# A change to a kernel

A Trainium2 kernel in raw Bass. Each change is traced through the code before it is run; then its result is given, and at the end why.

## The inputs

From the reference program:

~~~python
D_MODEL = 1024
BATCH = 1
SEQ = 1024
DEPTH = 2
HEAD_DIM = 64
Q_HEADS = 8
KV_HEADS = 2
GROUP = Q_HEADS // KV_HEADS
ATTN_WIDTH = Q_HEADS * HEAD_DIM
KV_WIDTH = KV_HEADS * HEAD_DIM
WINDOW = 128
BLOCK = 128
POOL_WIDTH = D_MODEL - ATTN_WIDTH
POOL_WINDOWS = (2, 4, 8, 16)
POOL_GROUPS = len(POOL_WINDOWS)
POOL_GC = POOL_WIDTH // POOL_GROUPS
EVEN_IN = ATTN_WIDTH + 2 * KV_WIDTH + ATTN_WIDTH + POOL_WIDTH + POOL_WIDTH
EVEN_MIX = ATTN_WIDTH + POOL_WIDTH
CONV_WIDTH = D_MODEL
CONV_K = 31
ODD_IN = 3 * CONV_WIDTH
EPS = 1e-6
NEG = -1e30
N_EVEN = (DEPTH + 1) // 2
N_ODD = DEPTH // 2
DEPTH_2 = 1
N_META = 16
D_MIX = D_MODEL
D_ATTN = D_MIX // 2
N_ATTN_HEADS = D_ATTN // HEAD_DIM
D_CONV = D_MIX - D_ATTN
N_CONV_GROUPS = D_CONV // HEAD_DIM
CONV_WIDTH_2 = 3
D_FF = 4 * D_MODEL
Q_BLOCK = 128
EPS_2 = 1e-5
NEG_INF = -1e30
D_IN_PROJ = 3 * D_ATTN + N_ATTN_HEADS + 3 * D_CONV
_drawn_inputs = setup_inputs
def setup_inputs(seed=0):
    out = dict(first_inputs(seed))
    for name, value in second_inputs(seed + 1).items():
        if name != "x":
            out[name + "_2"] = value
    return out
def setup_inputs(seed=0):
    import zlib
    import numpy as np
    out = dict(_drawn_inputs(seed))
    spreads = {}
    factors = {'a_sinks': 3.003,
     'c_ln_b': 3.596,
     'norm_mix_g_2': 3.249,
     'out_norm_g_2': 40.784,
     'norm_mlp_g_2': 12.432,
     'final_norm_g_2': 19.163}
    for name, (base, spread) in spreads.items():
        noise = np.random.default_rng([zlib.crc32(name.encode()), seed]).standard_normal(out[name].shape)
        drawn = base * np.exp(spread * noise) if base else spread * noise
        out[name] = __import__('jax').numpy.asarray(drawn.astype(out[name].dtype))
    for name, factor in factors.items():
        out[name] = (out[name] * factor).astype(out[name].dtype)
    return out
~~~

## The kernel

This version passes the check below. Parts that the changes do not touch are left out, as marked.

~~~python
from contextlib import ExitStack
import concourse.bass as bass
from concourse import mybir
ALU = mybir.AluOpType
ACT = mybir.ActivationFunctionType
AX = mybir.AxisListType
F32 = mybir.dt.float32
F32R = mybir.dt.float32r
BF16 = mybir.dt.bfloat16
I32 = mybir.dt.int32
P = 128
S = 1024
D = 1024
KD = D // P
# ... lines 15 to 24 left out
TAPS = 31
# ... lines 26 to 40 left out
OUT0, IN1, OUT1, IN2 = "out0", "in1", "out1", "in2"
# ... lines 42 to 46 left out
WORDER = [C_IN0 + n for n in ORDER0]
P_OUT0 = (len(WORDER), len(WORDER) + KD)
WORDER += 2 * list(range(C_OUT0, C_IN1))
P_IN1A = len(WORDER)
# ... lines 51 to 62 left out
P_IN2A = len(WORDER)
# ... lines 64 to 113 left out
JOBS += [(OUT1, k, 0) for k in range(KD)]
JOBS += [(N_G, g, 1) for g in range(KD)]
JOBS += [(IN2, c, 0) for c in range(8)]
JOBS += [(OUT1, k, 1) for k in range(KD)]
JOBS += [(IN2, c, 0) for c in range(17, 21)]
JOBS += [(IN2, c, 1) for c in (*range(8), *range(17, 21))]
JOB = {job: n for n, job in enumerate(JOBS)}
SUM_AT = [[P_IN1A + n for n in range(8, 16)] + [P_IN1B + n for n in (0, 1, 2, 3, 3, 4, 5, 6, 7, 8, 8, 9)]
          + [P_GATEA + n for n in range(8)] + [P_IN1C, P_IN1C + 1],
          [P_IN1C + n for n in range(3, 6)] + [P_OUT1A + n for n in (0, 1, 2, 2, 3, 4, 5, 5, 6, 7)]
          + [P_GATEB + n for n in (0, 1, 2, 2, 3, 4, 5, 5, 6, 7)] + [P_IN2A + n for n in (0, 1, 2, 2, 3, 4, 5)]]
assert [len(at) for at in SUM_AT] == [TAPS - 1, TAPS - 1]
MOVED = 1 + [p >= P_GATEB + 7 for p in SUM_AT[1]].index(True)
# ... lines 127 to 130 left out
USE_MLP = USE0 + 18 + len(REST) + KD
X_IN0, X_OUT0, X_IN1, X_OUT1, X_IN2, X_MLP = 0, (8, 16), (24, 32), (40, 56), (48, 64), 72
G_PRE0, G_POST0, G_PRE1, G_POST1, G_DWB, G_LNG, G_LNB, G_MIX, G_OUTN, G_MLP = range(10)
NGAIN = 10
NW = 3
N_PRE0, N_MLP = range(2)
H_POST0, H_PRE1, H_LN, H_POST1, H_MIX = range(5)
# ... lines 138 to 145 stand in the diff
        self.sem = sem
        self.n = 0
    def by(self, ins):
        self.n += 1
        ins.then_inc(self.sem, 1)
        return self.n
def pieces(lo, hi):
# ... lines 153 to 156 left out
def build(nc, x, meta, weights, gains, taps, pool_w, pool_scale, conv_w, b_f, sinks, final_g, out):
    with ExitStack() as ctx:
# ... lines 159 to 169 left out
        X = fixed("X", [P, KD, S])
# ... lines 171 to 216 left out
        G1 = at("G1", [P, KD, TAPS - 1 + S], area)
        YG = at("YG", [P, KD, S], area + 33728)
# ... lines 219 to 221 left out
        TAPW = at("TAPW", [P, KD, TAPS], area + 74688)
        ONES = at("ONES", [P, P], o_dist)
        XMT = G1[0:META, 1, TAPS - 1:]
# ... lines 225 to 303 left out
        PS = ctx.enter_context(nc.psum_tensor("PS", [P, 8 * HALF], F32))
# ... lines 305 to 312 left out
        def bank(b, n=1):
            return PS[:, b * HALF:(b + n) * HALF]
# ... lines 315 to 326 left out
        x_hi = sem("x_hi")
        x_split = sem("x_split")
# ... lines 329 to 355 left out
        h_added = [sem("sq_added_a"), sem("sq_added_b")]
# ... lines 357 to 361 left out
        h_scaled = [sem("x_scaled_a"), sem("x_scaled_b")]
# ... lines 363 to 478 left out
        def w_low(*which):
            return P_END + W_LOWS.index(which) + 1
        def x_high(*which):
            return X_MLP + HIGHS.index(which) + 1
        def x_low(*which):
            return X_MLP + LOWS.index(which) + 1
# ... lines 485 to 493 left out
        def made2(c, q):
            return len(PRODUCTS) + 7 * c + order_at(c).index(q) + 1
        def accumulated(c, q):
            return USE_MLP + 4 * c + next(i for i, qs in enumerate(paired_at(c)) if q in qs) + 1
        def acc(j, q):
            n = next(i for i, qs in enumerate(PAIRED) if q in qs)
            half = PAIRED[n].index(q)
# ... lines 501 to 530 left out
        def tokens(h):
            return slice(h * HALF, (h + 1) * HALF)
        def conv_out(h):
            return slice(0, HALF) if h == 0 else slice(TAPS - 1 + HALF, TAPS - 1 + S)
        def taps_of(h):
            return [*range(1, TAPS), 0] if h == 0 else list(range(TAPS))
# ... lines 537 to 541 left out
            n = JOB[job]
            eng.wait_ge(bank_free[n % 4], n // 4 + 1)
        def freed_by(ins, job):
            ins.then_inc(bank_free[JOB[job] % 4], 1)
        def tap_acc(q):
            return SSUMH[1] if q == 0 else SQH[:, 1, 0, :]
        def tap_buffer(h, i, q):
            moved = h == 1 and i >= MOVED
# ... lines 550 to 557 stand in the diff
            return bank((6, 4)[c % 2] if c < 8 else 6)[:, 0:LB]
        def slot_queries(eng, h):
            c, e = divmod(h, 2)
            own, other = slice(HD * e, HD * (e + 1)), slice(HD * (1 - e), HD * (2 - e))
            eng.wait_ge(kq_lo, 2 * c + 2)
            eng.dma_start(QQ[e][own, :].bitcast(F32), QH2[own, :].bitcast(F32)).then_inc(slot_in[e], 16)
            eng.dma_start(QQ[e][other, :].bitcast(F32), QH2[own, :].bitcast(F32)).then_inc(slot_in[e], 16)
# ... lines 565 to 567 left out
        def _(sp):
# ... lines 569 to 575 left out
            def keep_x(k):
                if k == 0:
                    sp.wait_ge(x_split, X_IN2[1] + KD)
                sp.dma_start(XD[:, k, :], X[:, k, :]).then_inc(x_kept, 16)
# ... lines 580 to 624 left out
            for p in range(1, P_IN2B + 6):
                load(p)
                if 6 <= p < 10:
                    sp.wait_ge(squared, KD)
                    sp.wait_ge(x_split, X_IN0 + KD)
                    sp.dma_start(XD0[:, 2 * p - 12:2 * p - 10, :], X[:, 2 * p - 12:2 * p - 10, :]).then_inc(x_kept, 16)
                k = p - P_OUT0[0] - 3
                if 0 <= k < KD:
# ... lines 633 to 635 left out
                    sp.dma_start(X[:, k, :], XD0[:, k, :]).then_inc(x_back, 16)
# ... lines 637 to 659 left out
            sp.dma_start(X[:, 0:4, :], XD[:, 0:4, :]).then_inc(x_back, 16)
            sp.dma_start(X[:, 4:8, :], XD[:, 4:8, :]).then_inc(x_back, 16)
# ... lines 662 to 684 left out
            sp.wait_ge(t_sum, SUMS.index((3, 3)) + 1)
# ... lines 686 to 697 left out
            def load_op(gr, r):
                if gr >= 1:
                    sp.wait_ge(a_hi, highs_done(TILES.index((gr - 1, r)), 0))
# ... lines 701 to 709 left out
            def load_h(m):
# ... lines 711 to 717 left out
                sp.dma_start(HT[t][:], HKEPT[:, 2 * j + e, tokens(half)]).then_inc(x_in[t], 16)
# ... lines 719 to 766 left out
        def _(pool):
# ... lines 768 to 830 left out
            def add_tap(h, i, q):
                pool.wait_ge(tap_product, 2 * TAPS * h + 2 * i + q + 1)
# ... lines 833 to 858 left out
            def sums(n):
# ... lines 860 to 862 left out
                if n == 1:
                    pool.wait_ge(x_kept, 16 * (4 + 2 * KD))
                    pool.wait_ge(t_sum, SUMS.index((3, 3)) + 1)
# ... lines 866 to 875 left out
            def low_sums(n):
                for i in range(2):
                    pool.wait_ge(ws_hi, 4 * n + 2 * i + 2)
                    two = slice(2 * i, 2 * i + 2)
# ... lines 880 to 940 left out
            def sums_v(i):
# ... lines 942 to 962 left out
                for h in range(2):
                    two = slice(2 * h, 2 * h + 2)
                    pool.wait_ge(ws_hi, 4 * NP + 2 * i + h + 1)
                    g.tensor_tensor(VSL[e][:, two], VS[e][:, two], VSH[e][:, two].bitcast(F32),
# ... lines 967 to 989 left out
        def _(pe):
# ... lines 991 to 1006 left out
            def chunk(p, x_ready, meta=False, hooks=None):
# ... lines 1008 to 1012 left out
                for k in range(KD):
                    for hook in (hooks or {}).get(k, ()):
                        hook()
                    pe.wait_ge(x_split, x_ready + k + 1)
# ... lines 1017 to 1025 left out
            def half_job(p, job, x_ready=None, hooks=()):
# ... lines 1027 to 1029 left out
                if n >= 4:
                    wait_freed(pe, JOBS[n - 4])
                for k in range(KD):
                    for at_k, hook in hooks:
                        if at_k == k:
                            hook()
                    if x_ready is not None:
                        pe.wait_ge(x_split, x_ready + k + 1)
                    m = three(ring(job), WH[:, u, k * P:(k + 1) * P], WL[:, u, k * P:(k + 1) * P],
                              XH[:, k, tokens(h)], XL[:, k, tokens(h)], k == 0, k == KD - 1, ((0, HALF),))
                m.then_inc(half_full, 1)
            def front_job(p, job, before, x_ready=None, hooks=()):
                u = p % NW
                pe.wait_ge(w_ready, p + 1)
                wait_freed(pe, JOBS[JOB[job] - 4])
                if before is not None:
                    wait_freed(pe, before)
                parts = ((ring(job)[:, 0:LA], 0, LA), (beyond(job[1]), LA, LA + LB))
                for k in range(KD):
                    for at_k, hook in hooks:
                        if at_k == k:
                            hook()
                    if x_ready is not None:
                        pe.wait_ge(x_split, x_ready + k + 1)
                    for dst, a, b in parts:
                        m = three(dst, WH[:, u, k * P:(k + 1) * P], WL[:, u, k * P:(k + 1) * P],
                                  XHM[:, k, a:b], XLM[:, k, a:b], k == 0, k == KD - 1, ((0, b - a),))
                m.then_inc(half_full, 1)
            def key_job(p, job, before, hooks=()):
                u = p % NW
                pe.wait_ge(w_ready, p + 1)
                wait_freed(pe, JOBS[JOB[job] - 4])
                for dst, a, b in ((ring(job)[:, 0:LA], 0, LA), (beyond(job[1]), LA, LA + LB)):
                    if a == LA:
                        wait_freed(pe, before)
                    for k in range(KD):
                        for at_k, hook in hooks:
                            if at_k == k + (KD if a else 0):
                                hook()
                        m = three(dst, WH[:, u, k * P:(k + 1) * P], WL[:, u, k * P:(k + 1) * P],
                                  XHM[:, k, a:b], XLM[:, k, a:b], k == 0, k == KD - 1, ((0, b - a),))
                m.then_inc(half_full, 1)
            def norm_sum(n, ssum=SSUM):
                pe.wait_ge(consts, 7)
                pe.wait_ge(sq_added, (KD - 1) * (n + 1))
                for b in range(NB):
                    m = nc.tensor.matmul(bank(6)[0:8, 0:P], COLSEL[:, 7 - b:15 - b], ssum[:, b * P:(b + 1) * P],
                                         start=b == 0, stop=b == NB - 1, skip_group_check=True)
                m.then_inc(n_sum, 1)
# ... lines 1079 to 1084 left out
            def half_sum(h, e):
                pe.wait_ge(h_added[h], (KD - 1) * (e + 1))
                for b in range(4):
                    m = nc.tensor.matmul(bank(4 + h)[0:8, 0:P], COLSEL[:, 7 - b:15 - b], SSUMH[h][:, b * P:(b + 1) * P],
                                         start=b == 0, stop=b == 3, skip_group_check=True)
                m.then_inc(h_sum[h], 1)
            def half_wide(h, e):
                pe.wait_ge(h_inv[h], e + 1)
                for b in range(4):
                    m = nc.tensor.matmul(bank(4 + h)[:, b * P:(b + 1) * P], ROWSEL[:, b, :], RTH[h][:],
                                         start=True, stop=True, skip_group_check=True)
                m.then_inc(h_wide[h], 1)
            def block0():
# ... lines 1098 to 1105 left out
                def pool_mix(g):
                    if g == 0:
                        pe.wait_ge(evacuated, USE0 + 18)
                    elif g == 1:
                        pe.wait_ge(s0_max, UNITS0)
                    elif g == 2:
# ... lines 1112 to 1192 left out
            def mean1(h):
                for c in range(KD):
                    if c in SUM_GROUPS:
                        pe.wait_ge(group_ready, 2 * h + SUM_GROUPS.index(c) + 1)
                    else:
                        pe.wait_ge(cf_ready[h], CONV_GROUPS[h].index(6 if (h, c) == (1, 0) else c) + 1)
# ... lines 1199 to 1207 left out
            def out0():
# ... lines 1209 to 1211 left out
                for k in range(KD):
                    hooks = {0: ((4, lambda: half_sum(0, H_POST0)),), 4: ((5, lambda: half_sum(0, H_PRE1)),)}.get(k, ())
                    half_job(P_OUT0[1] + k, (OUT0, k, 1), X_OUT0[1] if k == 0 else None, hooks)
                    if k == 0:
                        half_wide(0, H_POST0)
                    if k == 4:
                        half_wide(0, H_PRE1)
            def in1():
                for i in range(2 * KD):
                    hooks = {0: ((4, lambda: half_sum(1, H_POST0)),),
                             4: ((5, lambda: half_sum(1, H_PRE1)),)}.get(i, ())
                    half_job(P_IN1A + i, ((N_B, N_A)[i % 2], GLU_ORDER[i // 2], 0), X_IN1[0] if i == 0 else None, hooks)
                    if i == 0:
                        half_wide(1, H_POST0)
                    if i == 4:
                        half_wide(1, H_PRE1)
                for i in range(10):
                    half_job(P_IN1B + i, ((N_B, N_A)[i % 2], GLU_ORDER[i // 2], 1), X_IN1[1] if i == 0 else None)
                for k in range(KD):
                    half_job(P_GATEA + k, (N_G, k, 0))
                mean1(0)
                for i in range(6):
                    hooks = {2: ((7, lambda: half_sum(0, H_LN)),), 3: ((5, lambda: half_wide(0, H_LN)),)}.get(i, ())
                    half_job(P_IN1C + i, ((N_A, N_B)[LAST_GLU[i][1]], LAST_GLU[i][0], 1), None, hooks)
            def out1_in2():
# ... lines 1237 to 1244 stand in the diff
                    hooks = ((1, lambda: half_sum(1, H_LN)), (5, lambda: half_wide(1, H_LN))) if c == 7 else ()
                    front_job(P_IN2A + c, (IN2, c, 0), (IN2, c - 2, 0) if c >= 2 else None,
                              X_IN2[0] if c == 0 else None, hooks)
                    if c == 4:
                        mean1(1)
                for k in range(KD):
                    half_job(P_OUT1B + k, (OUT1, k, 1), X_OUT1[1] if k == 0 else None)
                for c in range(4):
                    hooks = {0: ((6, lambda: half_sum(1, H_POST1)),), 3: ((KD + 1, lambda: half_sum(1, H_MIX)),)}.get(c, ())
                    key_job(P_KA + c, (IN2, 17 + c, 0), (IN2, 16 + c if c else 6, 0), hooks)
                    if c == 0:
                        half_wide(1, H_POST1)
                half_wide(1, H_MIX)
                for i, c in enumerate((*range(8), *range(17, 21))):
                    half_job(P_IN2B + i, (IN2, c, 1), X_IN2[1] if i == 0 else None)
# ... lines 1260 to 1394 left out
            def product(n, q):
# ... lines 1396 to 1404 left out
                elif q == 2:
                    if n < 2:
                        pe.wait_ge(evacuated, USE_MLP)
                    else:
                        pe.wait_ge(ff_copied, COPIES.index((n, 1)) + 1)
# ... lines 1410 to 1442 left out
                for k in range(4):
                    if n == 0:
                        if q == 1:
                            pe.wait_ge(x_split, x_low(0, k))
                        elif q == 2:
                            pe.wait_ge(x_split, x_low(0, 4 + k))
                        elif q == 5:
                            pe.wait_ge(x_split, x_low(1, k))
                        elif q in (4, 6, 7):
                            pe.wait_ge(x_split, x_low({6: 2, 7: 3, 4: 4}[q], k // 2))
# ... lines 1453 to 1467 left out
            def product_v(c, q):
# ... lines 1469 to 1471 left out
                if c % FG == 0:
                    pe.wait_ge(a_split, lows_done(TILES.index((gr, r))))
# ... lines 1474 to 1551 left out
        def _(act):
# ... lines 1553 to 1560 left out
            def half_hi(h, k, src):
                nc.scalar.activation(XH[:, k, tokens(h)], src, ACT.Copy).then_inc(x_hi, 1)
            def half_square(h, e, k, src):
                if k == 0 and e > 0:
                    act.wait_ge(h_added[h], (KD - 1) * e)
                if k >= 3:
                    act.wait_ge(h_added[h], (KD - 1) * e + k - 2)
                dst = bank(SQ_BANK[h, e]) if k == 0 else SQH[:, h, k % 2, :]
                nc.scalar.activation(dst, src, ACT.Square).then_inc(h_squared[h], 1)
            def half_root(h, e):
                act.wait_ge(h_sum[h], e + 1)
                nc.scalar.activation(RTH[h][:], bank(4 + h)[0:8, 0:P], ACT.Sqrt, scale=1.0 / D,
                                     bias=EPS[0:8, 1:2] if e == H_MIX else EPS[0:8, 0:1]).then_inc(h_root[h], 1)
# ... lines 1574 to 1584 left out
            for k in range(KD):
                hi(k, X[:, k, :], G_PRE0)
            for k in range(KD):
                square(N_PRE0, k, X[:, k, :])
# ... lines 1589 to 1619 left out
            for h in range(2):
                for k in range(KD):
# ... lines 1622 to 1628 left out
                    half_hi(h, k, P0[:, GA0 + k if k < 4 else GB0 + k - 4, tokens(h)])
            def half_out(h, stage, e, k):
                job = (stage, k, h)
                wait_full(act, job)
                half_square(h, e, k, ring(job))
                freed_by(nc.scalar.copy(YG[:, k, tokens(h)], ring(job)), job)
            def new_squares(h, e, ks):
                for k in ks:
                    act.wait_ge(h_new[h], KD * (e == H_MIX) + k + 1)
                    half_square(h, e, k, X[:, k, tokens(h)])
# ... lines 1639 to 1645 stand in the diff
                    h, n = divmod(made[0], 2 * TAPS)
                    i, q = divmod(n, 2)
                    if SUM_AT[h][max(i, 1) - 1] > p + 4 - h:
                        return
                    c, j = SUM_GROUPS[q], taps_of(h)[i]
                    tap, col = TAPW[:, c, j:j + 1], G1[:, c, h * HALF + j:(h + 1) * HALF + j]
                    if i == 0:
                        wait_freed(act, (N_A, c, h))
                        if h == 0:
                            act.wait_ge(taps_in, 16)
                            act.wait_ge(h_new[1], KD)
                            act.wait_ge(h_sum[1], H_PRE1 + 1)
                        else:
                            act.wait_ge(group_ready, q + 1)
                        nc.scalar.activation(tap_acc(q), col, ACT.Identity, scale=tap,
                                             bias=GAINS[:, G_DWB, c:c + 1]).then_inc(tap_product, 1)
                    else:
                        if h == 1 and i == MOVED:
                            act.wait_ge(h_new[0], KD + 4)
                        if i >= 3 and not (h == 1 and MOVED <= i < MOVED + 2):
                            act.wait_ge(tap_sum[q], summed_in(h, i - 2))
                        nc.scalar.activation(tap_buffer(h, i, q), col, ACT.Copy, scale=tap).then_inc(tap_product, 1)
                    made[0] += 1
            def sigmoid_b(h, i):
                job = (N_B, GLU_ORDER[i], h)
                wait_full(act, job)
                freed_by(nc.scalar.activation(G1[:, GLU_ORDER[i], TAPS - 1 + h * HALF:TAPS - 1 + (h + 1) * HALF], ring(job),
                                              ACT.Sigmoid), job)
            act.wait_ge(x_split, X_OUT0[1] + KD)
            for k in range(KD):
                half_out(0, OUT0, H_POST0, k)
# ... lines 1677 to 1690 left out
            half_root(0, H_POST0)
            half_out(1, OUT0, H_POST0, 0)
            half_out(1, OUT0, H_POST0, 1)
            new_squares(0, H_PRE1, range(4))
            half_out(1, OUT0, H_POST0, 2)
            new_squares(0, H_PRE1, range(4, KD))
            half_out(1, OUT0, H_POST0, 3)
            half_root(0, H_PRE1)
            half_out(1, OUT0, H_POST0, 4)
            scaled_hi(0, H_PRE1, range(4))
            half_out(1, OUT0, H_POST0, 5)
            scaled_hi(0, H_PRE1, range(4, KD))
            half_out(1, OUT0, H_POST0, 6)
            half_out(1, OUT0, H_POST0, 7)
            half_root(1, H_POST0)
            sigmoid_b(0, 0)
            new_squares(1, H_PRE1, range(4))
            sigmoid_b(0, 1)
# ... lines 1709 to 1714 stand in the diff
            tap_products(P_IN1A + 6)
            for i in range(4, KD):
                sigmoid_b(0, i)
                tap_products(P_IN1A + 2 * i)
            def silu_gate(h, g):
                job = (N_G, g, h)
                wait_full(act, job)
                freed_by(nc.scalar.activation(YG[:, g, tokens(h)], ring(job), ACT.Silu), job)
# ... lines 1723 to 1726 left out
            def gated_hi(h, between=()):
                for k in range(KD + 1):
                    if k >= 2:
                        act.wait_ge(y1_ready[h], k)
                        half_hi(h, k - 1, bank(GATED_BANKS[h][(k - 1) % 2]))
                    if k < KD:
                        act.wait_ge(cn_ready[h], k + 1)
                        if k >= 2:
                            act.wait_ge(x_split, X_OUT1[h] + k - 1)
                        nc.scalar.activation(bank(GATED_BANKS[h][k % 2]), G1[:, k, conv_out(h)], ACT.Silu,
                                             bias=GAINS[:, G_LNB, k:k + 1]).then_inc(cn_silu[h], 1)
                    if k == 1:
                        act.wait_ge(y1_ready[h], 1)
                        half_hi(h, 0, bank(GATED_BANKS[h][0]))
# ... lines 1741 to 1743 left out
            for i in range(5):
                sigmoid_b(1, i)
                tap_products(P_IN1B + 2 * i)
            act.wait_ge(x_split, X_IN1[1] + KD)
            for g in range(KD):
                silu_gate(0, g)
                tap_products(P_GATEA + g)
# ... lines 1751 to 1753 left out
            tap_products(P_IN1C)
            sigmoid_b(1, 6)
            tap_products(P_IN1C + 1)
            sigmoid_b(1, 7)
            half_root(0, H_LN)
            tap_products(P_IN1C + 2)
            gated_hi(0, ((1, lambda: tap_products(P_IN1C + 3)), (3, lambda: tap_products(P_IN1C + 4)),
                         (6, lambda: tap_products(P_IN1C + 5))))
            def gate_b(g):
# ... lines 1763 to 1765 left out
                tap_products(P_GATEB + g)
            for k in range(KD):
                half_out(0, OUT1, H_POST1, k)
                tap_products(P_OUT1A + k)
            half_root(0, H_POST1)
            gate_b(0)
            new_squares(0, H_MIX, range(4))
            gate_b(1)
            gate_b(2)
            new_squares(0, H_MIX, range(4, KD))
            gate_b(3)
            half_root(0, H_MIX)
            gate_b(4)
            scaled_hi(0, H_MIX, range(4))
            gate_b(5)
            scaled_hi(0, H_MIX, range(4, KD))
            gate_b(6)
            gate_b(7)
            tap_products(P_IN2A)
            def front_copy(c, dst):
                job = (IN2, c, 0)
                wait_full(act, job)
                nc.scalar.copy(dst[:, 0:LA], ring(job)[:, 0:LA])
                freed_by(nc.scalar.copy(dst[:, LA:LA + LB], beyond(c)), job)
            def back_copy(c, dst):
                job = (IN2, c, 1)
                wait_full(act, job)
                freed_by(nc.scalar.copy(dst[:, LA + LB:L], ring(job)), job)
# ... lines 1794 to 1853 left out
            def keys_hi(c):
# ... lines 1855 to 1858 left out
                else:
                    wait_freed(act, (IN2, 20, 1))
# ... lines 1861 to 1930 left out
            def gained_hi(k):
                act.wait_ge(t_sum, SUMS.index((1, k)) + 1)
                nc.scalar.activation(TH[1][:, k, :], TS[1][:, k, :], ACT.Copy).then_inc(x_hi, 1)
            for i, k in enumerate(OUT2):
                act.wait_ge(evacuated, USE[C_OUT2 + i] + 1)
                act.dma_start(HKEPT[:, k, :], X[:, k, :]).then_inc(x_kept, 16)
# ... lines 1937 to 1940 left out
                nc.scalar.activation(bank(4, 2) if i else RB[:], X[:, k, :], ACT.Square).then_inc(squared, 1)
                if k < 4:
                    act.wait_ge(x_split, x_low(0, k))
# ... lines 1944 to 1949 left out
            def sums_hi(i):
                for part in range(2):
                    act.wait_ge(t_sum, SUMS.index((i, 2 * part + 1)) + 1)
                    two = slice(2 * part, 2 * part + 2)
                    nc.scalar.activation(TH[i][:, two, :], TS[i][:, two, :], ACT.Copy).then_inc(x_hi, 1)
            def weights_hi(n):
                if n == 1:
                    act.wait_ge(x_split, x_low(0, KD - 1))
# ... lines 1958 to 1972 left out
            def square_kept(n, t):
# ... lines 1974 to 1976 left out
                if t != R12:
                    act.wait_ge(squared, KD * (N_MLP + 1) + SQUARED.index((n, t)) + 1)
# ... lines 1979 to 1995 left out
            def sums_v_hi(i):
                for h in range(2):
                    two = slice(2 * h, 2 * h + 2)
                    act.wait_ge(ff_sum, S_OUT + 4 * i + 2 * h + 2)
                    nc.scalar.activation(VSH[i % 2][:, two], VS[i % 2][:, two], ACT.Copy).then_inc(ws_hi, 1)
# ... lines 2001 to 2047 left out
        def _(dve):
            def then(ins):
                dve.wait_ge(step.sem, step.by(ins))
            def lo(x_ready, k, src, gain):
                dve.wait_ge(x_hi, x_ready + k + 1)
                v.scalar_tensor_tensor(out=XL[:, k, :], in0=src, scalar=GAINS[:, gain, k:k + 1], in1=XH[:, k, :].bitcast(F32),
                                       op0=ALU.mult, op1=ALU.subtract).then_inc(x_split, 1)
            def half_lo(h, x_ready, k, src):
                dve.wait_ge(x_hi, x_ready[h] + k + 1)
                v.tensor_tensor(XL[:, k, tokens(h)], src, XH[:, k, tokens(h)].bitcast(F32),
                                ALU.subtract).then_inc(x_split, 1)
            def half_add(h, e, k):
                dve.wait_ge(h_squared[h], KD * e + k + 1)
                if k >= 2:
                    dve.wait_ge(h_added[h], (KD - 1) * e + k - 1)
                so_far = bank(SQ_BANK[h, e])
                v.tensor_tensor(so_far if k < KD - 1 else SSUMH[h], so_far, SQH[:, h, k % 2, :],
                                ALU.add).then_inc(h_added[h], 1)
            def half_inverse(h, e):
                dve.wait_ge(h_root[h], e + 1)
                v.reciprocal(RTH[h][:], RTH[h][:]).then_inc(h_inv[h], 1)
# ... lines 2069 to 2087 left out
            for b in range(NB):
                dve.wait_ge(psum_full, b + 1)
                v.tensor_copy(X[:, :, b * P:(b + 1) * P], slot(b).rearrange("p (k t) -> p k t", k=KD)).then_inc(evacuated, 1)
# ... lines 2091 to 2191 left out
            for h in range(2):
                for k in range(KD):
# ... lines 2194 to 2197 left out
                    half_lo(h, X_OUT0, k, P0[:, GA0 + k if k < 4 else GB0 + k - 4, tokens(h)])
            then(v.memset(G1[:, :, 0:TAPS - 1], 0.0))
            then(v.memset(ONES[:], 1.0))
            def add_output(h, stage, e, gain, ks, beside=None):
                if stage == OUT0:
                    dve.wait_ge(x_back, 16 * KD)
                for k in ks:
                    if k == 0:
                        dve.wait_ge(h_wide[h], e + 1)
                    wait_freed(dve, (stage, k, h))
                    y, x_ = YG[:, k, tokens(h)], X[:, k, tokens(h)]
                    scaled = bank(ADD_BANK[h, e]) if (h, e) in ADD_BANK else y
                    if k >= 1:
                        dve.wait_ge(h_new[h], KD * (e == H_POST1) + k)
                    n = step.by(v.scalar_tensor_tensor(out=scaled, in0=y, scalar=GAINS[:, gain, k:k + 1],
                                                       in1=bank(4 + h), op0=ALU.mult, op1=ALU.mult))
                    if beside is not None:
                        beside(k)
                    dve.wait_ge(step.sem, n)
                    v.tensor_tensor(x_, x_, scaled, ALU.add).then_inc(h_new[h], 1)
                    if k >= 3:
                        half_add(h, e + 1, k - 2)
            def scaled_lo(h, e, x_ready, gain, ks):
                n = KD * (e == H_MIX)
                for k in ks:
                    if k == 0:
                        dve.wait_ge(h_wide[h], e + 1)
                        dve.wait_ge(h_new[h], n + KD)
# ... lines 2226 to 2236 stand in the diff
                wait_freed(dve, (N_B, g, h))
                dst = G1[:, g, TAPS - 1 + h * HALF:TAPS - 1 + (h + 1) * HALF]
                freed_by(v.tensor_tensor(dst, ring((N_A, g, h)), dst, ALU.mult), (N_A, g, h))
            summed, closed = {}, {}
            def tap(h, g, i, b):
                j = taps_of(h)[i]
                src, weight = G1[:, g, h * HALF + j:(h + 1) * HALF + j], TAPW[:, g, j:j + 1]
                if i == 0:
                    wait_freed(dve, (N_A, g, h))
                    dve.wait_ge(x_split, X_IN1[1] + KD)
                    if b in closed:
                        dve.wait_ge(*closed[b])
                    ins = v.tensor_scalar(bank(b), src, weight, GAINS[:, G_DWB, g:g + 1], ALU.mult, ALU.add)
                else:
                    was, n = summed[h, g]
                    dve.wait_ge(step.sem, n)
                    last = i == TAPS - 1
                    ins = v.scalar_tensor_tensor(out=src if last else bank(b), in0=src, scalar=weight, in1=bank(was),
                                                 op0=ALU.mult, op1=ALU.add)
                if i < TAPS - 1:
                    summed[h, g] = b, step.by(ins)
                else:
                    ins.then_inc(cf_ready[h], 1)
                    closed[b] = (cf_ready[h], CONV_GROUPS[h].index(g) + 1)
            def conv(h, g, first, end):
                for i in range(first, end):
                    tap(h, g, i, 7)
            def pair(h, g, g2, later, glus):
                for i in range(TAPS + later):
                    if i in glus:
                        glu(*glus[i])
                    if i < TAPS:
                        tap(h, g, i, 7)
                    if i >= later:
                        tap(h, g2, i - later, 6)
            def split(h, g):
                sums, n = (7, 6), {}
                for i in range(TAPS - 1):
# ... lines 2275 to 2284 left out
                j = taps_of(h)[TAPS - 1]
# ... lines 2286 to 2290 left out
                closed[7] = closed[6] = (cf_ready[h], CONV_GROUPS[h].index(g) + 1)
            def mids(h, between=None):
                dve.wait_ge(mu_sum, h + 1)
                for k in range(KD):
                    if k == 6 and between is not None:
# ... lines 2296 to 2299 left out
                    if k >= 2:
                        half_add(h, H_LN, k - 1)
                half_add(h, H_LN, KD - 1)
            def normed(h, between=()):
                dve.wait_ge(h_wide[h], H_LN + 1)
                dve.wait_ge(cf_mid[h], KD)
                for k in range(KD + 2):
# ... lines 2307 to 2310 left out
                    if 1 <= k <= KD:
# ... lines 2312 to 2314 left out
                        v.tensor_tensor(y, y, YG[:, k - 1, tokens(h)], ALU.mult).then_inc(y1_ready[h], 1)
                    if k >= 2:
                        dve.wait_ge(y1_ready[h], k - 1)
                        half_lo(h, X_OUT1, k - 2, bank(GATED_BANKS[h][(k - 2) % 2]))
# ... lines 2319 to 2321 left out
            for k in range(1, KD):
                half_add(0, H_POST0, k)
# ... lines 2324 to 2336 left out
            half_inverse(0, H_POST0)
            add_output(0, OUT0, H_POST0, G_POST0, range(4))
            half_add(1, H_POST0, 1)
            add_output(0, OUT0, H_POST0, G_POST0, range(4, KD))
            half_add(0, H_PRE1, 6)
            half_add(0, H_PRE1, 7)
            half_add(1, H_POST0, 2)
            half_inverse(0, H_PRE1)
            half_add(1, H_POST0, 3)
            half_add(1, H_POST0, 4)
            scaled_lo(0, H_PRE1, X_IN1, G_PRE1, range(5))
            half_add(1, H_POST0, 5)
            scaled_lo(0, H_PRE1, X_IN1, G_PRE1, range(5, KD + 1))
            half_add(1, H_POST0, 6)
            half_add(1, H_POST0, 7)
            half_inverse(1, H_POST0)
            dve.wait_ge(taps_in, 16)
            add_output(1, OUT0, H_POST0, G_POST0, range(4))
            glu(0, 0)
            add_output(1, OUT0, H_POST0, G_POST0, range(4, KD))
            half_add(1, H_PRE1, 6)
            half_add(1, H_PRE1, 7)
            glu(0, 1)
            half_inverse(1, H_PRE1)
            scaled_lo(1, H_PRE1, X_IN1, G_PRE1, range(4))
            glu(0, 2)
            scaled_lo(1, H_PRE1, X_IN1, G_PRE1, range(4, KD + 1))
            pair(0, 0, 1, 3, {2: (0, 3), 8: (0, 4), 17: (0, 5), 26: (0, 6), 33: (0, 7)})
            pair(0, 2, 3, 0, {9: (1, 0), 18: (1, 1), 28: (1, 2)})
            pair(0, 6, 7, 0, {4: (1, 3), 13: (1, 4)})
            split(1, 0)
            conv(1, 1, 0, 3)
            mids(0)
            conv(1, 1, 3, 8)
# ... lines 2371 to 2410 stand in the diff
                wait_full(dve, job)
# ... lines 2412 to 2424 stand in the diff
            normed(1, ((5, lambda: front_product(3)),))
            for k in range(1, KD):
                half_add(1, H_POST1, k)
            half_inverse(1, H_POST1)
            add_output(1, OUT1, H_POST1, G_POST1, range(KD))
            half_add(1, H_MIX, 6)
            half_add(1, H_MIX, 7)
            half_inverse(1, H_MIX)
            wait_freed(dve, (IN2, 20, 0))
            scaled_lo(1, H_MIX, X_IN2, G_MIX, range(KD + 1))
            def take_long(c, dst, add=None):
# ... lines 2436 to 2438 left out
                if add is None:
# ... lines 2440 to 2445 left out
            for c in range(4):
                job = (IN2, 2 * c + 1, 1)
                wait_full(dve, job)
                wait_freed(dve, (IN2, 2 * c, 1))
                freed_by(v.tensor_tensor(CU[:, c, LA + LB:L], ring(job), CU[:, c, LA + LB:L], ALU.mult), job)
            for c in range(4):
                t = T2[0][:, 0:S]
                if c == 0:
                    wait_freed(dve, (IN2, 7, 1))
# ... lines 2455 to 2479 left out
            for c in range(4):
# ... lines 2481 to 2483 left out
                elif c == 1:
                    dve.wait_ge(cum_kept, 32)
                elif c >= 2:
# ... lines 2487 to 2496 left out
            def max_part(h, i):
                dve.wait_ge(m2_full, NB * h + i + 1)
                w = min(META + P * (i + 1), S)
                if i == 0:
                    if h >= 1:
                        dve.wait_ge(m2_turned, h)
                    then(v.tensor_reduce(SMALL[:, 28:29], bank(6)[:, w:w + META], AX.X, ALU.max))
                v.tensor_reduce(SMALL[:, 20 + i:21 + i], bank(max_bank(h, i), 2)[:, 0:w], AX.X, ALU.max).then_inc(m2_part, 1)
# ... lines 2505 to 2597 left out
            def gained(k):
                dve.wait_ge(x_gained, k + 1)
                v.tensor_tensor(TS[1][:, k, :], X[:, k, HALF:], X[:, k, 0:HALF], ALU.subtract).then_inc(t_sum, 1)
            def gained_lo(k):
                dve.wait_ge(x_hi, x_high(1, k))
                v.tensor_tensor(TL[1][:, k, :], TS[1][:, k, :], TH[1][:, k, :].bitcast(F32),
                                ALU.subtract).then_inc(x_split, 1)
            def operand_lo(k):
# ... lines 2606 to 2608 left out
                v.scalar_tensor_tensor(out=dst, in0=src, scalar=GAINS[:, G_MLP, k:k + 1], in1=high.bitcast(F32),
                                       op0=ALU.mult, op1=ALU.subtract).then_inc(x_split, 1)
            def third(k):
                v.scalar_tensor_tensor(out=TS[3][:, k, :], in0=X[:, k + 4, HALF:], scalar=GAINS[:, G_MLP, k + 4:k + 5],
                                       in1=X[:, k, HALF:], op0=ALU.mult, op1=ALU.subtract).then_inc(t_sum, 1)
            def second(k):
                dve.wait_ge(t_sum, SUMS.index((3, k)) + 1)
                v.tensor_tensor(TS[2][:, k, :], TS[3][:, k, :], X[:, k, 0:HALF], ALU.add).then_inc(t_sum, 1)
            def fourth(k):
                dve.wait_ge(t_sum, SUMS.index((2, k)) + 1)
                dve.wait_ge(x_split, x_low(0, k + 4))
# ... lines 2620 to 2628 left out
            def sums_lo(i):
                for part in range(2):
                    two = slice(2 * part, 2 * part + 2)
                    dve.wait_ge(x_hi, x_high(i, part))
                    dve.wait_ge(t_sum, len(SUMS) if i != 3 else SUMS.index((2, 3)) + 1)
                    v.tensor_tensor(TL[i][:, two, :], TS[i][:, two, :], TH[i][:, two, :].bitcast(F32),
                                    ALU.subtract).then_inc(x_split, 1)
            for i, k in enumerate(OUT2):
# ... lines 2637 to 2640 left out
                v.tensor_tensor(X[:, k, :], X[:, k, :], slot(use), ALU.add).then_inc(evacuated, 1)
# ... lines 2642 to 2664 left out
            def take_product(n, t):
# ... lines 2666 to 2671 left out
                if t == U2:
                    made(6)
                    dve.wait_ge(ff_copied, COPIES.index((n, 1)) + 1)
# ... lines 2675 to 2685 left out
                elif t == C11:
                    dve.wait_ge(ff_copied, COPIES.index((n, 2)) + 1)
# ... lines 2688 to 2709 left out
            def sums_out(n):
                r11, r12, r21, r22 = (rows_of(n, q) for q in range(4))
                dve.wait_ge(squared, KD * (N_MLP + 1) + SQUARED.index((n, R12)) + 1)
# ... lines 2713 to 2869 left out
~~~

## The check

Each version is built for the chip and then run in the instruction-level simulator with its race detector on. The run must end, and the outputs must be finite and agree with the reference within bounds. A version can fail by a data race, a semaphore race, a deadlock, NaN or inf, wrong values, a read of memory that it has not written, or a refusal by the build. The simulator fills memory that was never written with NaN and refuses most reads of bytes that still belong to an earlier tile.

## Change 1, to the kernel above

~~~diff
--- before.py
+++ after.py
@@ -138,8 +138,8 @@
 LA = LB = 264
 SQ_BANK = {(0, H_POST0): 6, (0, H_PRE1): 6, (0, H_LN): 6, (0, H_POST1): 5, (0, H_MIX): 5,
            (1, H_POST0): 5, (1, H_PRE1): 6, (1, H_LN): 7, (1, H_POST1): 7, (1, H_MIX): 7}
-ADD_BANK = {(0, H_POST0): 7, (1, H_POST0): 7, (1, H_POST1): 4}
-SCALED_BANKS = {(0, H_PRE1): (6, 7), (1, H_PRE1): (6, 7), (1, H_MIX): (6, 7)}
+ADD_BANK = {(0, H_POST0): 7, (1, H_POST0): 7, (0, H_POST1): 6, (1, H_POST1): 4}
+SCALED_BANKS = {(0, H_PRE1): (6, 7), (1, H_PRE1): (6, 7), (0, H_MIX): (5, 6), (1, H_MIX): (6, 7)}
 GATED_BANKS = ((5, 6), (6, 7))
 class Signal:
     def __init__(self, sem):
@@ -550,8 +550,6 @@
             return YG[:, 2 * q + i % 2 + (0 if moved else 4), tokens(0 if moved else 1)]
         def summed_in(h, i):
             return (TAPS - 2) * h + i
-        def scaled_to(h, e, k):
-            return YG[:, 6 + k % 2, tokens(0)] if (h, e) == (0, H_MIX) else bank(SCALED_BANKS[h, e][k % 2])
         def max_bank(h, i):
             return 4 if h < 2 and i % 2 == 1 else 6
         def beyond(c):
@@ -1237,8 +1235,8 @@
                 for k in range(KD):
                     half_job(P_OUT1A + k, (OUT1, k, 0), X_OUT1[0] if k == 0 else None)
                 for k in range(KD):
-                    hooks = {0: ((6, lambda: half_sum(0, H_POST1)),), 1: ((2, lambda: half_wide(0, H_POST1)),),
-                             5: ((0, lambda: half_sum(0, H_MIX)), (6, lambda: half_wide(0, H_MIX)))}.get(k, ())
+                    hooks = {0: ((4, lambda: half_sum(0, H_POST1)),), 1: ((1, lambda: half_wide(0, H_POST1)),),
+                             5: ((1, lambda: half_sum(0, H_MIX)), (5, lambda: half_wide(0, H_MIX)))}.get(k, ())
                     half_job(P_GATEB + k, (N_G, k, 1), None, hooks)
                 pe.wait_ge(m_split, 1)
                 for c in range(8):
@@ -1639,7 +1637,7 @@
             def scaled_hi(h, e, ks):
                 for k in ks:
                     act.wait_ge(h_scaled[h], KD * (e == H_MIX) + k + 1)
-                    half_hi(h, k, scaled_to(h, e, k))
+                    half_hi(h, k, bank(SCALED_BANKS[h, e][k % 2]))
             made = [0]
             def tap_products(p):
                 while made[0] < 4 * TAPS:
@@ -1709,6 +1707,7 @@
             new_squares(1, H_PRE1, range(4, KD))
             half_root(1, H_PRE1)
             sigmoid_b(0, 2)
+            tap_products(P_IN1A + 4)
             scaled_hi(1, H_PRE1, range(4))
             sigmoid_b(0, 3)
             scaled_hi(1, H_PRE1, range(4, KD))
@@ -2226,11 +2225,11 @@
                     if k < KD:
                         if k >= 2:
                             dve.wait_ge(x_split, x_ready[h] + k - 1)
-                        v.scalar_tensor_tensor(out=scaled_to(h, e, k), in0=X[:, k, tokens(h)],
+                        v.scalar_tensor_tensor(out=bank(SCALED_BANKS[h, e][k % 2]), in0=X[:, k, tokens(h)],
                                                scalar=GAINS[:, gain, k:k + 1], in1=bank(4 + h), op0=ALU.mult,
                                                op1=ALU.mult).then_inc(h_scaled[h], 1)
                     if k >= 1:
-                        half_lo(h, x_ready, k - 1, scaled_to(h, e, k - 1))
+                        half_lo(h, x_ready, k - 1, bank(SCALED_BANKS[h, e][(k - 1) % 2]))
             def glu(h, i):
                 g = GLU_ORDER[i]
                 wait_full(dve, (N_A, g, h))
@@ -2371,40 +2370,28 @@
             half_inverse(0, H_LN)
             conv(1, 1, 8, 10)
             normed(0, ((2, lambda: glu(1, 5)), (5, lambda: glu(1, 6))))
-            def two(n):
-                if n < 21:
-                    tap(1, 1, 10 + n, 7)
-                elif n < 21 + TAPS:
-                    tap(1, 3, n - 21, 7)
+            dve.wait_ge(x_split, X_OUT1[0] + KD)
+            added = (7, 11, 14, 18, 22, 26, 30)
+            for i in range(TAPS):
+                if i == 4:
+                    glu(1, 7)
+                if i in added:
+                    half_add(0, H_POST1, 1 + added.index(i))
+                if i < 21:
+                    tap(1, 1, 10 + i, 7)
                 else:
-                    tap(1, 7, n - 21 - TAPS, 7)
-                if n < TAPS:
-                    tap(1, 2, n, 6)
-                else:
-                    tap(1, 6, n - TAPS, 6)
-            dve.wait_ge(x_split, X_OUT1[0] + KD)
-            added = (11, 15, 19, 22, 26, 30, 34)
-            for n in range(38):
-                if n == 4:
-                    glu(1, 7)
-                if n in added:
-                    half_add(0, H_POST1, 1 + added.index(n))
-                if n == 37:
-                    half_inverse(0, H_POST1)
-                two(n)
-            add_output(0, OUT1, H_POST1, G_POST1, range(KD), lambda k: tap(1, 3, 17 + k, 7))
+                    tap(1, 3, i - 21, 7)
+                tap(1, 2, i, 6)
+            conv(1, 3, 10, 11)
+            half_inverse(0, H_POST1)
+            conv(1, 3, 11, 13)
+            add_output(0, OUT1, H_POST1, G_POST1, range(KD), lambda k: tap(1, 3, 13 + k, 7))
             half_add(0, H_MIX, 6)
-            tap(1, 6, 7, 6)
+            conv(1, 3, 21, 22)
             half_add(0, H_MIX, 7)
-            for i in range(3):
-                tap(1, 3, 25 + i, 7)
-                if i == 0:
-                    dve.wait_ge(h_added[0], (KD - 1) * (H_MIX + 1))
-                tap(1, 6, 8 + i, 5)
+            conv(1, 3, 22, 25)
             half_inverse(0, H_MIX)
-            for i in range(3):
-                tap(1, 3, 28 + i, 7)
-                tap(1, 6, 11 + i, 5)
+            conv(1, 3, 25, 27)
             scaled_lo(0, H_MIX, X_IN2, G_MIX, range(KD + 1))
             def front_product(c):
                 job = (IN2, 2 * c + 1, 0)
@@ -2412,13 +2399,17 @@
                 wait_freed(dve, (IN2, 2 * c, 0))
                 v.tensor_tensor(CU[:, c, 0:LA], ring(job)[:, 0:LA], CU[:, c, 0:LA], ALU.mult)
                 freed_by(v.tensor_tensor(CU[:, c, LA:LA + LB], beyond(2 * c + 1), CU[:, c, LA:LA + LB], ALU.mult), job)
-            for i in range(TAPS):
-                if i == 12:
-                    front_product(0)
-                tap(1, 7, i, 7)
-                if i < 17:
-                    tap(1, 6, 14 + i, 5)
-            front_product(1)
+            for i in range(TAPS + 4):
+                if i in (12, 22):
+                    front_product((12, 22).index(i))
+                if i < 4:
+                    tap(1, 3, 27 + i, 7)
+                else:
+                    tap(1, 7, i - 4, 7)
+                if i == 0:
+                    dve.wait_ge(x_split, X_IN2[0] + KD)
+                if i < TAPS:
+                    tap(1, 6, i, 5)
             mids(1, lambda: front_product(2))
             half_inverse(1, H_LN)
             wait_freed(dve, (IN2, 6, 0))
~~~

### Trace

1. Hunks in order.
 - `ADD_BANK` gains `(0, H_POST1): 6`; `SCALED_BANKS` gains `(0, H_MIX): (5, 6)`.
 - `scaled_to` goes; its rows `YG[:, 6 + k % 2, tokens(0)]` for `(0, H_MIX)` become PSUM banks 5 and 6.
 - PE hooks in the GATEB jobs: `half_sum`/`half_wide` for `(0, H_POST1)` and `(0, H_MIX)` move by a few k.
 - ACT `scaled_hi` reads the bank form.
 - ACT gains `tap_products(P_IN1A + 4)` after `sigmoid_b(0, 2)`.
 - DVE `scaled_lo` writes and reads the bank form.
 - DVE tap schedule: `two` goes, taps of groups 1, 2, 3, 6, 7 are laid out anew on banks 5, 6, 7, and a wait for `X_IN2[0] + KD` appears.
 - `front_product(1)` moves to i = 22; `front_product(0)` stays at i = 12.

2. Tap coverage, group by group. `tap(1, 1, 10 + i, 7)` for i 0..20 gives 10..30. `tap(1, 3, i - 21, 7)` gives 0..9, then 10, 11..12, then `13 + k` gives 13..20, then 21, 22..24, 25..26, and `27 + i` gives 27..30. Group 2 gets 0..30 in bank 6, group 6 gets 0..30 in bank 5, group 7 gets `i - 4` = 0..30. Every tap appears once. Groups end in the order 1, 2, 3, 6, 7, as they did before, so the `cf_ready` ranks are unchanged.

3. Added ACT `tap_products(P_IN1A + 4)`. The guard allows `SUM_AT[0][max(i,1)-1]` up to P_IN1A + 8: i = 0 and 1 pass, i = 2 (P_IN1A + 9) returns. So four products are issued. Could one deadlock before `scaled_hi(1, H_PRE1)`? It waits `h_new[1] >= 8` and `h_sum[1] >= 2`; the preceding `half_root(1, H_PRE1)` already needed the latter. The glu of the SUM groups must precede. `SUM_GROUPS` and `GLU_ORDER` are not printed, but DVE convolves 0, 1, 2, 3, 6, 7 for half 0, which leaves 4 and 5, and `pair(0, 0, 1, ...)` needs group 0 after three glus, so 4 and 5 come first. `glu(0, 0)` and `glu(0, 1)` precede DVE's `half_inverse(1, H_PRE1)`, so no cycle arises. The accumulators `SSUMH[1]` and `SQH[:, 1, 0, :]` are free once `h_sum[1]` is 2; the YG buffers of half 1 are free once `h_new[1]` is 8.

4. `half_add(0, H_POST1)` at 7, 11, ..., 30 makes seven adds with k = 1..7, then `half_inverse` after `conv(1, 3, 10, 11)`. The PE hook at k = 4 of the first GATEB job waits `h_added`, which DVE supplies without needing the later jobs. No cycle.

5. `add_output(0, OUT1, ...)` now writes `bank(6)`. Who used bank 6 last? `tap(1, 2, 30, 6)` reads it through bank `was` on the same engine. The write waits `h_wide[0]`, and DVE has since waited on `step` increments of taps issued after that read; VectorE is a strict FIFO. For k >= 1 the wait on `h_new` orders the bank against the previous add. ACT and DVE use of `GATED_BANKS[0]` ended before `x_split >= X_OUT1[0] + KD`. This part holds.

6. `scaled_lo(0, H_MIX)` now alternates banks 5 (k even) and 6 (k odd). Bank 5: the squares of `(0, H_MIX)` were there; `h_wide` for `H_MIX` follows the sum of them, so it is free. Reuse by k + 2 waits `x_split >= 48 + k - 1`, which follows both the ACT and the DVE read of k - 2. Between ACT and DVE the alternation is sound. Group 6's first tap in bank 5 waits `X_IN2[0] + KD` = 56, after all eight lows; sound as well.

7. Who else writes bank 6 in this span? `beyond(c)` returns `bank((6, 4)[c % 2] if c < 8 else 6)[:, 0:LB]`, so PE's `front_job(P_IN2A + 0, (IN2, 0, 0), None, X_IN2[0])` writes bank 6. Its `parts` loop is inside the k loop: at k = 0, after `pe.wait_ge(x_split, x_ready + k + 1)` = 49, it issues the ring part and at once the `beyond` part. Is all use of bank 6 by `scaled_lo` finished at `x_split` = 49?

8. By hand, DVE `scaled_lo`: trip k = 0 writes bank 5. Trip k = 1 writes bank 6, then `half_lo(0)` raises `x_split` to 49. Trip k = 2 writes bank 5, then `half_lo(1)` reads bank 6 and raises it to 50. Trip k = 3 waits 50 and writes bank 6. Trip k = 7 writes bank 6, and trip 8 reads it, reaching 56. So at 49 the ACT read of bank 6 for k = 1, the DVE low of k = 1 and the writes for k = 3, 5, 7 may all still be to come. PE's next waits are 50, 51 and so on, each of which up to 55 passes with later bank 6 use outstanding.

9. Can other PE waits close this? `before` is `None` for c = 0. `wait_freed(pe, JOBS[n - 4])`: the four jobs before `(IN2, 0, 0)` are `(N_G, 4..7, 1)`, so it waits for gate 4, which ACT frees in `gate_b(4)`, ahead of `scaled_hi(0, H_MIX, range(4))`. It gives nothing about bank 6. `half_wide(0, H_MIX)` precedes the whole of `scaled_lo`. `pe.wait_ge(m_split, 1)` stands in front; its producer is not printed. The DVE lines from `add_output` through `front_product` are all in the diff and raise no `m_split`, and the printed ACT lines between `scaled_hi` and `front_copy` raise none.

10. `w_ready` for P_IN2A: its producer is left out. If Pool gates it on tap products, ACT issues products two to three places ahead (`p + 4 - h`): those for P_IN2A go out with `gate_b(5)`, between the two halves of `scaled_hi`. That would still leave k = 5 and k = 7 in bank 6 unordered. By contrast, the half 1 case, which also uses bank 6, has `wait_freed(dve, (IN2, 20, 0))` before its `scaled_lo`; half 0 has no counterpart here.

11. Was this pairing safe before the change? The scaled rows were in YG, and group 6's taps left bank 6 at `tap(1, 6, 8, 5)`, ahead of `scaled_lo`, so `x_split` >= 49 covered every earlier bank 6 use. The change removes that cover. The Trainium skill's PSUM page says that TensorE writing and VectorE or ScalarE accessing one bank and quadrant at once raises a collision and is not arbitrated, so a semaphore guard by bank is needed.

12. Remaining places. `front_product(1)` at i = 22 needs `(IN2, 3, 0)`, whose job waits on `(IN2, 1, 0)`, freed by `front_product(0)` at i = 12; `mean1(1)` comes after c = 4, so no cycle. `tap_buffer` after `MOVED` waits `h_new[0] >= KD + 4`, after YG 0..3 have been read; this is sound.

13. Weighing: coverage, ranks and progress hold. The fault is bank 6, shared by `scaled_lo`/`scaled_hi` of `(0, H_MIX)` and the first `front_job`, ordered only by `x_split >= 49`. In time PE may well arrive late, since two gate jobs stand between, but no printed wait imposes that; overlap would also give wrong lows. The doubt is the unprinted producers of `m_split` and `w_ready`. The forecast is a data race in PSUM bank 6.

Verdict before the run: it fails with a data race (chance of passing: 27 in 100).

### Result

The version failed with a data race.

~~~text
PsumBankConflict: PSUM bank conflict (core 0): PE WRITE(PS) and the earlier Activation READ(PS) both use PSUM bank 6, partitions 0-31, and nothing orders them: the earlier instruction is Activation instruction #432 and engine PE is only synchronized with Activation instructions through #428.
Prior Instruction I-14895 : ACT Activation wait:S[x_scaled_a]>=16 out=[dt.float32r@XHM_50_set+7296:[[8320, 128], [1, 512]]] in=[dt.float32@PS_set+3072:[[4096, 128], [1, 512]], 0, 1, 0] func=ActivationFunctionType.Copy  update:S[x_hi]++1
Current Instruction I-7031 :  PE Matmult out=[dt.float32@PS_set+3072:[[4096, 128], [1, 264]]] in=[dt.float32r@XHM_50_set+264:[[8320, 128], [1, 264]], dt.float32r@WH_54_set:[[3072, 128], [1, 128]]] start_tensor_calc=True stop_tensor_calc=False tile_size=(128, 128) tile_position=(0, 0) 
~~~

## Trying a fix

Steps 7 to 9 found it. PE's matmul into PS+3072, bank 6, is the k = 0 `beyond(0)` part; Activation's read waiting `x_scaled_a` >= 16 is `scaled_hi` with k = 7. The repair must hold PE until `x_split` reaches `X_IN2[0] + KD`.

~~~diff
--- before.py
+++ after.py
@@ -1240,4 +1240,5 @@
                     half_job(P_GATEB + k, (N_G, k, 1), None, hooks)
                 pe.wait_ge(m_split, 1)
+                pe.wait_ge(x_split, X_IN2[0] + KD)
                 for c in range(8):
                     hooks = ((1, lambda: half_sum(1, H_LN)), (5, lambda: half_wide(1, H_LN))) if c == 7 else ()
~~~

The count 56 comes with the low of k = 7, which follows the last Activation and VectorE uses of bank 6. Both producers need only gate jobs and sums that PE issued earlier, so no cycle is visible. Later increments of `x_split` follow the counted ones. The remaining risk is a second conflict in the new tap layout, or an ordering with left-out lines, that this early stop hid. Chance of passing: 84 in 100.

The patched version passed the check.

The pass confirms that no race remained behind this one in the simulator; it was not run on a chip. The added wait cures the fault but orders more than bank 6 needs: the ring part of job `(IN2, 0, 0)` uses another bank, yet it too now waits for 56. That gives up its overlap with `scaled_lo`, and the per-k `x_split` waits of that job now hold nothing back. A wait before the first `beyond(0)` write would do. The try's "need only gate jobs and sums that PE issued earlier" says too much: most of the tap products that ACT issues before the two halves of `scaled_hi` also wait on `tap_sum`, which Pool's left-out lines raise. That no cycle runs through them rests on the pass, not on the printed code.

## Why change 1 failed

The deciding rule, from the Trainium skill's PSUM page, is that engines on one bank and quadrant need a semaphore between them. Before the change, `scaled_to` put the rows of `(0, H_MIX)` in YG, and the other uses of bank 6 ended before `scaled_lo`. On a chip an overlap raises `PSUM_COLLISION` and corrupts reads; whether these two overlap is not run.

The trace in hindsight. The forecast was right. Steps 7 and 8 decided it.

Step 6 is false in "Reuse by k + 2 waits `x_split` >= 48 + k - 1": trip k + 2 waits 48 + k + 1, as step 8's own 50 for k = 3 shows. Step 10 is false in "two to three places ahead": `p + 4 - h` gives three for half 1, four for half 0.

Step 3's "so 4 and 5 come first" was a guess, since `GLU_ORDER` is left out; the patched version keeps that call and passes. Steps 9, 10 and 13 left `m_split` and `w_ready` open; the message settles that neither closes the fault: PE is synchronized only through #428, short of #432. Yet the read for k = 0, which is what 49 covers, stands at least seven ACT instructions before #432, so #428 lies past it. Some other wait orders PE a little further, and step 13 is false in "ordered only by `x_split >= 49`".

To carry over. When scratch moves from SBUF into a PSUM bank, find the next use of that bank and quadrant by another engine and check that its first access, not its last, is ordered after the last earlier access, read or write. A per-k wait inside an interleaved loop orders only the work that its count covers.
